# A change to a kernel

A Trainium2 kernel in raw Bass. Each change is traced through the code before it is run; then its result is given, and at the end why.

## The inputs

From the reference program:

~~~python
D_MODEL = 1024
BATCH = 1
SEQ = 256
DEPTH = 2
GRID_W = 64
CTX_LEN = 256
Q_BLOCK = 128
ROPE_BASE = 10000.0
EPS = 1e-6
MLA_HEADS = 8
MLA_NOPE = 64
MLA_ROPE = 32
MLA_QK = MLA_NOPE + MLA_ROPE
MLA_V = 64
MLA_Q_RANK = 384
MLA_KV_RANK = 256
GQA_HEADS = 8
GQA_KV_HEADS = 2
GQA_GROUP = GQA_HEADS // GQA_KV_HEADS
GQA_DIM = 64
FOUR_GROUPS = 4
FOUR_GROUP_DIM = 128
FOUR_WIDTH = FOUR_GROUPS * FOUR_GROUP_DIM
D_FF = 2816
CONV_W = 3
N_BRANCH = 3
KV_COLS = MLA_KV_RANK + MLA_ROPE + 2 * GQA_KV_HEADS * GQA_DIM
Q_COLS = MLA_Q_RANK + GQA_HEADS * GQA_DIM
FOUR_START = KV_COLS + Q_COLS
GATE_START = FOUR_START + FOUR_WIDTH
IN_COLS = GATE_START + N_BRANCH * D_MODEL
A_HEADS = 8
A_HEAD_DIM = 64
A_WIDTH = A_HEADS * A_HEAD_DIM
DILATED_PATTERNS = ((128, 1), (512, 4), (2048, 16))
A_HALF_STEPS = 64
A_BLOCK = 64
REL_BUCKETS = 32
REL_MAX_DISTANCE = 1024
B_HEADS = 4
B_KEY_DIM = 128
B_VAL_DIM = 256
B_K_WIDTH = B_HEADS * B_KEY_DIM
B_V_WIDTH = B_HEADS * B_VAL_DIM
CHUNK = 32
def setup_inputs(seed=0):
    out = dict(first_inputs(seed))
    for name, value in second_inputs(seed + 1).items():
        if name != "x":
            out[name + "_2"] = value
    return out
def setup_inputs(seed=0):
    import zlib
    import numpy as np
    out = dict(_drawn_inputs(seed))
    spreads = {}
    factors = {'ctx': 2.968,
     'b_mod': 3.808,
     'g_norm1': 8.0,
     'g_norm2': 6.056,
     'g_cq': 8.0,
     'g_ckv': 8.0,
     'g_qn_mla': 8.0,
     'g_kn_mla': 8.0,
     'g_qn_gqa': 8.0,
     'g_kn_gqa': 8.0,
     'conv_b': 8.0,
     'gla_gate_up_2': 2.674,
     'gla_gate_bias_2': 7.741,
     'gla_norm_2': 28.764,
     'hgrn_lower_bounds_2': 8.0,
     'hgrn_norm_2': 25.542,
     'rel_bias_2': 8.0}
    for name, (base, spread) in spreads.items():
        noise = np.random.default_rng([zlib.crc32(name.encode()), seed]).standard_normal(out[name].shape)
        drawn = base * np.exp(spread * noise) if base else spread * noise
        out[name] = __import__('jax').numpy.asarray(drawn.astype(out[name].dtype))
    for name, factor in factors.items():
        out[name] = (out[name] * factor).astype(out[name].dtype)
    return out
~~~

## The kernel

This version passes the check below. Parts that the changes do not touch are left out, as marked.

~~~python
from contextlib import ExitStack
import concourse.bass as bass
import numpy as np
from concourse import mybir
F32 = mybir.dt.float32
F32R = mybir.dt.float32r
U32 = mybir.dt.uint32
ALU = mybir.AluOpType
ACT = mybir.ActivationFunctionType
AX = mybir.AxisListType
P = 128
D = 1024
KD = D // P
SEQ = 256
DEPTH = 2
# ... lines 16 to 26 left out
D_FF = 2816
KF = D_FF // P
MOD = 6 * D
MOD_TILES = MOD // P
# ... lines 31 to 46 left out
DEEPNORM_ALPHA = (2 * DEPTH) ** 0.25
# ... lines 48 to 55 left out
CHUNK8 = KD * COLS
WIDE = 512
WIDE_ROWS = CHUNK8 // WIDE
DOWN_ROWS = (4, 4, 4, 4, 3, 3)
AFTER_DOWN = tuple(WIDE * k for k in DOWN_ROWS[1:] + (WIDE_ROWS,))
OUT_PARTS = 3
GEMM_BANKS = 4
SHEET_ROWS = [109, 88, 109, 88, 52, DEPTH * MOD_TILES, 2 * KD]
T_TAP0, T_TAP1, T_G1, T_G2, T_CKV, T_CQ = 0, 44, 88, 96, 104, 106
# ... lines 65 to 70 stand in the diff
MOD_ROWS = 32 * (MOD_STRIPS - 1) + 2
MOD_DOUBLE, MOD_LAST, MOD_TURN, MOD_GATES = (), 22, 23, 32
MOD_FILLS = range(1, MOD_LAST + 1)
MOD_LATENT, MOD_HEAD = (2, 3), ((2, 0) * 4, (2, 0) * 3)
# ... lines 75 to 81 stand in the diff
        self.turn, self.made, self.reads = 0, 0, [0] * GEMM_BANKS
        self.loop = None
    def bank(self):
        b = self.turn % GEMM_BANKS
# ... lines 86 to 107 left out
class Tally:
    def __init__(self, sem):
        self.sem, self.n, self.loop = sem, 0, None
# ... lines 111 to 138 left out
def items_of(layer):
    return 4 if layer < DEPTH - 1 else 2
# ... lines 141 to 156 left out
    t, at = divmod(i, 16)
# ... lines 158 to 162 left out
def two_block_kernel(nc, a, out):
    ctx = ExitStack()
    with ctx:
        def sb(name, shape, dt=F32):
            return ctx.enter_context(nc.sbuf_tensor(name, shape, dt))
        def sem(name):
            return ctx.enter_context(nc.semaphore(name))
# ... lines 170 to 175 left out
        cols = sb("cols", [P, len(SHEET_ROWS), max(SHEET_ROWS)])
        g_rows = sb("g_rows", [P, DEPTH, 320])
        sil_c = sb("sil_c", [P, KD, 2])
        mod_t = sb("mod_t", [P, DEPTH, MOD_TILES, 2])
        mod_gain = sb("mod_gain", [P, DEPTH, 2, KD, 2])
# ... lines 181 to 184 left out
        gain_cols = sb("gain_cols", [P, DEPTH, 6])
# ... lines 186 to 196 left out
        def rows(n, at, words):
            start, region = [r for r in regions if r[0] <= at][-1]
            return region[0:n, at - start:at - start + words]
        def view(at, *shape):
            return shaped(rows(P, at, int(np.prod(shape))), shape)
# ... lines 202 to 215 left out
        sheets = view(X + 16000, len(SHEET_ROWS), P)
        first_rows = rows(MOD_ROWS, X + 8192, 2 * D)
        head_row = rows(MOD_ROWS, X + 15744, 8704).rearrange("p (a n) -> p a n", a=2)[:, :, 4096:4096 + COLS]
        wide_row = rows(MOD_ROWS, X + 24064, WIDE)
        first_w = [view(at, CHUNK8) for at in (SPLIT, SPLIT + SLOT, X + 16896, X + 21648,
                                               SPLIT + 2 * SLOT, SPLIT + 3 * SLOT, X + 12704, X + 2048)]
        onehot_sb = rows(BUCKETS, X + 20096, DIFFS)
        rel_sb = rows(BUCKETS, X + 20608, HEADS)
        lncount_sb = rows(HEADS, X + 20624, DIFFS)
        diff_sb = rows(HEADS, X + 21136, DIFFS)
# ... lines 226 to 247 left out
        gate_rows = rows(2 * KD, X + 17024, 512)
# ... lines 249 to 253 left out
        mT = view(X, KF, 512)
        mT_parts = (rounded("ffn_mid_coarse", X + KF * 512, KF, 512), rounded("ffn_mid_fine", X, KF, 512))
        conv_a, conv_v = view(X + 2 * KF * 512, 2, 512), view(X + 2 * KF * 512 + 1024, 2, 512)
        gate_b = [view(X + 18432, 2, D), view(X + 2 * KF * 512, 2, D)]
# ... lines 258 to 274 left out
        lrT = rows(2 * GATE_RANK, X + 24064, SEQ)
        up_sb = shaped(rows(2 * GATE_RANK, X + 16384, 2 * 512), (2, 512))
# ... lines 277 to 285 left out
        C_Q, C_K, C_G, C_V = 0, 1, 3, 5
        gate_dram = nc.dram_tensor("gate_rows", [2 * DEPTH, 2 * KD, P], F32, kind="Internal").ap()
        diff_dram = nc.dram_tensor("bias_by_distance", [HEADS, DIFFS], F32, kind="Internal").ap()
        first_loaded = sem("first_loaded")
# ... lines 290 to 295 stand in the diff
        bank_read = [sem(f"bank_read{i}") for i in range(GEMM_BANKS)]
        dve_done, act_done = sem("dve_done"), sem("act_done")
        banks_cleared = sem("banks_cleared")
        silu_ready, diff_ready, diff_saved = sem("silu_ready"), sem("diff_ready"), sem("diff_saved")
        mid_ready, mid_coarse = sem("mid_ready"), sem("mid_coarse")
        mod_ready, gates_saved, gates_loaded = sem("mod_ready"), sem("gates_saved"), sem("gates_loaded")
        x_done = sem("x_done")
        gains_ready, tables_ready, gqa_ready = sem("gains_ready"), sem("tables_ready"), sem("gqa_ready")
        roots_ready, xn_ready = sem("roots_ready"), sem("xn_ready")
        h_coarse, h_ready, act_coarse = sem("h_coarse"), sem("h_ready"), sem("act_coarse")
        h_half, h_even, odd_ready = sem("h_half"), sem("h_even"), sem("odd_ready")
        ukv_loaded, uq_loaded, dft_loaded = sem("ukv_loaded"), sem("uq_loaded"), sem("dft_loaded")
        raw_ready, sq_ready, ssh_ready = sem("raw_ready"), sem("sq_ready"), sem("ssh_ready")
        rsh_ready, nrm_ready = sem("rsh_ready"), sem("nrm_ready")
        scores_done, max_done, exp_done = sem("scores_done"), sem("max_done"), sem("exp_done")
        pT_done, pT_copied, biased = sem("pT_done"), sem("pT_copied"), sem("biased")
        conv_mid, silu_done, m_done = sem("conv_mid"), sem("silu_done"), sem("m_done")
        bias_loaded, up_cleared, up_loaded = sem("bias_loaded"), sem("up_cleared"), sem("up_loaded")
        tri_loaded, ln_loaded, ln_root = sem("tri_loaded"), sem("ln_loaded"), sem("ln_root")
        abs_ready, lng_ready, gate_ready = sem("abs_ready"), sem("lng_ready"), sem("gate_ready")
        d_ready, exps_ready = sem("d_ready"), sem("exps_ready")
        qe_ready, kd_ready, qd_ready = sem("qe_ready"), sem("kd_ready"), sem("qd_ready")
        span2_ready, span3_ready, crossed = sem("span2_ready"), sem("span3_ready"), sem("crossed")
        scan_read, o_sq, y_ready, turned_root = sem("scan_read"), sem("o_sq"), sem("y_ready"), sem("turned_root")
        f_ready, lb_ready, lb_diff = sem("f_ready"), sem("lb_ready"), sem("lb_diff")
        sums_ready, o_coarse, o_ready = sem("sums_ready"), sem("o_coarse"), sem("o_ready")
        out_saved, pool_piece = sem("out_saved"), sem("pool_piece")
# ... lines 323 to 332 left out
        def _(pe):
# ... lines 334 to 359 left out
            def evacuated(reads=None):
                for b in range(GEMM_BANKS):
                    if u.reads[b]:
                        pe.wait_ge(bank_read[b], u.reads_now(b) if reads is None else reads[b])
# ... lines 364 to 377 left out
            def transposes(ins, parts_in=P, width=P):
                ps = begin()
                for j, blk in enumerate(ins):
                    w = blk.shape[1]
                    mm = nc.tensor.transpose(ps[0:w, j * width:j * width + parts_in], blk, ident[0:parts_in, 0:parts_in])
                end(mm)
# ... lines 384 to 420 left out
            def latent_product(acts, t, w, k_rows, n, c0):
                ps = begin()
                for k in range(k_rows):
# ... lines 424 to 433 stand in the diff
                        mm = nc.tensor.matmul(ps[32 * k:32 * k + 2, 0:WIDE], sil_c[:, WIDE_ROWS * half + k, :], w[:, k, :],
                                              start=(half == 0), stop=(half == 1))
                end(mm)
                b = (u.turn - 1) % GEMM_BANKS
                first_copied[i] = (b, u.reads[b])
            def first_transposes(pair):
                b, n = first_copied[pair]
                pe.wait_ge(bank_read[b], n)
                transposes([first_rows[:, m * P:(m + 1) * P] for m in range(4 * pair, 4 * pair + 4)], parts_in=MOD_ROWS)
            def keep_busy(n):
                for _ in range(n):
                    nc.tensor.matmul(pb[7][:, 0:P], ident[:, :], ident[:, :], start=True, stop=True)
# ... lines 446 to 451 left out
            def mod_turn():
                b, n, pieces = mod_copied.pop()
                pe.wait_ge(bank_read[b], n)
                transposes(pieces, parts_in=MOD_ROWS)
# ... lines 456 to 477 left out
            def norm(nt, project=False):
                for t in range(nt):
                    if t == nt - 1 and not project:
                        keep_busy(11 if nt == 4 else 4)
                    xn_transposes(t)
                    if project and t == 1:
                        keep_busy(12)
# ... lines 485 to 500 left out
            def gain_transposes():
                pe.wait_ge(late_loaded, 16 * LATE_LOADS)
                for l in range(DEPTH):
                    ps = begin()
                    for j, (kind, which) in enumerate(GAIN_AT):
                        at, d = GAIN_AT[kind, which], GQA_DIM if which else MLA_QK
# ... lines 507 to 540 left out
            def heads_prep(l):
# ... lines 542 to 554 left out
                evacuated()
                pe.wait_ge(ukv_loaded, 16 * (l + 1))
                following = products(*tiles[0])
                for s, (kind, t) in enumerate(tiles):
# ... lines 559 to 563 left out
                    if l and s + 1 == len(tiles):
                        mod_turn()
                        keep_busy(4)
                    mla_transposes(kind, t, raw[s % 2], copied)
                    gqa_transposes(kind, t)
            def attend(l):
                evacuated()
# ... lines 571 to 634 left out
            def gate_transposes(reads):
                evacuated(reads)
                ps = begin()
                for l in range(DEPTH):
# ... lines 639 to 666 left out
            def merge(l):
# ... lines 668 to 676 left out
                with pe.Fori(0, KD // 2) as i:
                    enter_loop(i, 12, 14, [3, 5, 3, 5], True)
                    for _ in range(2):
# ... lines 680 to 684 left out
                        evacuated(turned)
# ... lines 686 to 731 left out
            def ffn_down(l):
# ... lines 733 to 735 left out
                with pe.Fori(0, D // WIDE) as i:
                    enter_loop(i, nt, parts_n - 1 + nt, [1] * parts_n, True)
                    k0, accs = 0, []
                    for part, rows in enumerate(DOWN_ROWS):
                        w = split_weights(rows, WIDE)
                        pe.wait_ge(m_done, made + k0 + rows)
                        for t in range(nt):
                            if part == 0:
                                accs.append(begin())
                            mm = token_rows(accs[t][:, :], mT_parts, k0, t, w, rows, WIDE, part == 0, part == parts_n - 1)
# ... lines 746 to 749 left out
                        k0 += rows
                    leave_loop(D // WIDE)
                seen[m_done].next(KF)
            pe.wait_ge(first_loaded, 16 * FIRST_LOADS)
# ... lines 754 to 771 stand in the diff
            first_turns(2, 0)
            first_turns(3, 0)
# ... lines 774 to 779 stand in the diff
            first_rows_of(0, 3, w, 0, 2)
            first_transposes(1)
            first_transposes(3)
            first_turns(0, 1)
# ... lines 784 to 792 left out
            for l in range(DEPTH):
# ... lines 794 to 798 left out
                keep_busy(6)
                attend(l)
                fourier(l)
                if l:
                    keep_busy(9)
                merge(l)
                mix_out(l)
                if l:
                    keep_busy(10)
                norm(items_of(l))
                keep_busy(18 if l else 9)
                ffn_up(l)
                ffn_down(l)
            def turn_x(updates_of, idle):
                for t in range(2):
                    keep_busy(idle[t])
# ... lines 815 to 817 left out
                keep_busy(idle[2])
                evacuated()
# ... lines 820 to 871 left out
            def scan_out(V, v, banks, scored):
                evacuated(scored)
# ... lines 874 to 931 left out
            evacuated()
# ... lines 933 to 995 left out
        def _(act):
# ... lines 997 to 1003 left out
            act.dma_start(sheets[0:KD, C_SHEET, :], a["c"][0].rearrange("(k p) -> k p", p=P)).then_inc(first_loaded, 16)
            act.dma_start(sheets[KD:2 * KD, C_SHEET, :], a["c_ctx"].rearrange("(k p) -> k p", p=P)).then_inc(first_loaded, 16)
# ... lines 1006 to 1011 left out
            def skip(n=1):
                for _ in range(n):
                    u.bank()
                    u.event()
# ... lines 1016 to 1022 left out
            def evacuated():
                for b in range(GEMM_BANKS):
                    if u.reads[b]:
                        act.wait_ge(bank_read[b], u.reads_now(b))
            def seen_next(s, by=1):
                act.wait_ge(s, seen[s].next(by))
            def copy_out(dst, m=P, n=512):
                b, ps = take()
                read(nc.scalar.copy(dst, ps[0:m, 0:n]), b)
            def split(size, loads=1, ahead=0):
                s, v = ring.next(loads)
                act.wait_ge(landed[s], v)
                act.wait_ge(gemm_done, u.made_now() + ahead)
                p = coarse.n % PAIRS
                nc.scalar.copy(w_co[:, p, 0:size], raw_w[:, s, 0:size]).then_inc(coarse_ready, 1)
                coarse.next()
# ... lines 1039 to 1044 left out
            def coarse_of(dst):
                b, ps = take()
                n = dst.shape[1] * dst.shape[2]
                nc.scalar.copy(dst, ps[:, 0:n].rearrange("p (k t) -> p k t", k=dst.shape[1])).then_inc(act_coarse, 1)
            mod_halves, mod_rows = [0], [0]
            def mod_turn():
                skip()
# ... lines 1052 to 1075 left out
            def norm(l, second, nt, updates):
# ... lines 1077 to 1082 left out
                for t in range(nt):
# ... lines 1084 to 1100 left out
                    skip()
                    if not second:
                        if t == nt - 1:
                            split(CHUNK8)
                        if t >= 1:
                            copy_out(proj[:, t - 1, 0:COLS], n=COLS)
                if not second:
                    copy_out(proj[:, nt - 1, 0:COLS], n=COLS)
                if second:
                    seen[h_even].next()
# ... lines 1111 to 1116 stand in the diff
                b, ps = take()
                for j in range(2):
                    k = 4 * half + j
                    m = nc.scalar.activation(affine[:, t % 2, k, :], ps[:, j * P:(j + 1) * P], ACT.Identity,
# ... lines 1121 to 1128 left out
                skip()
# ... lines 1130 to 1132 left out
            def first_norm():
# ... lines 1134 to 1136 left out
                skip()
                act.wait_ge(ctx_loaded, 16)
                squares_of_x([2, 3])
                settle()
# ... lines 1141 to 1146 stand in the diff
                half_norm(0, 1)
                half_norm(1, 1)
                u.event()
                half_norm(2, 1)
# ... lines 1151 to 1158 left out
            def project(l):
                spans, (at, tail) = wide_spans(l), tail_span(l)
                sizes = [CHUNK8 if width == WIDE else WIDE_ROWS * width for _, width in spans]
                for j, (c, width) in enumerate(spans):
# ... lines 1163 to 1170 left out
                    for t, m in wide_tiles(l, c, width):
                        if t % 2 == 0:
                            copy_out(proj[:, t, c:c + m], n=m)
                        else:
                            skip()
                if tail:
                    for t in range(items_of(l)):
                        if t % 2 == 0:
                            copy_out(proj[:, t, at:AT_GATE], n=tail)
                        else:
                            skip()
            def latent_roots(l):
                full = items_of(l)
                sqrt_table()
                evacuated()
# ... lines 1186 to 1199 left out
            def gain_columns():
                act.wait_ge(gains_ready, 1)
                for l in range(DEPTH):
# ... lines 1203 to 1211 left out
            def latents(l):
                full = items_of(l)
                for t in range(4):
# ... lines 1215 to 1217 left out
                    for k in range(2):
                        mm = nc.scalar.activation(latkv[:, k, t * P:(t + 1) * P], ps[:, k * P:(k + 1) * P], ACT.Identity,
                                                  scale=cols[:, 2 * l, T_CKV + k:T_CKV + k + 1])
                    read(mm, b)
                    if t < full:
                        skip()
                if l == 0:
                    gain_columns()
            def heads_prep(l):
                tiles = prep_tiles(l)
                def raw_of(s):
                    kind, t = tiles[s]
                    dst = raw[s % 2]
                    if kind == "q":
                        for half in range(2):
                            b, ps = take()
                            read(nc.scalar.copy(dst[:, half * 384:(half + 1) * 384], ps[:, 0:384]), b)
                            act.wait_ge(bank_read[b], u.reads_now(b))
                        return
                    rv = dst.rearrange("p (h d) -> p h d", h=HEADS)
# ... lines 1238 to 1252 left out
                def roots_of(kind):
                    seen_next(ssh_ready)
                    for which in range(2):
                        heads, d = (GQA_HEADS_OF[kind], GQA_DIM) if which else (HEADS, MLA_QK)
                        scale, e = (1.0 / d, 0) if kind == "k" else (1.0, 1 + which)
                        m = nc.scalar.activation(small[:, 16 + 8 * which:16 + 8 * which + heads],
                                                 small[:, 8 * which:8 * which + heads],
                                                 ACT.Sqrt, scale=scale, bias=eps[:, e:e + 1])
                        if which:
# ... lines 1262 to 1264 left out
                def turned_mla(kind, t):
                    gain = 2 * int(kind == "k") + int(t < ROPED_TILES)
                    for h0 in range(0, HEADS, 4):
                        dst = kT[:, h0:h0 + 4, t * P:(t + 1) * P] if kind == "k" else qT[t][:, 0, h0:h0 + 4, :]
                        b, ps = take()
                        read(nc.scalar.activation(dst[0:MLA_QK], ps[0:MLA_QK, :].rearrange("p (h t) -> p h t", h=4), ACT.Identity,
                                                  scale=gain_cols[0:MLA_QK, l, gain:gain + 1]), b)
                def turned_gqa(kind, t):
                    def copy(dst, src):
                        if t < ROPED_TILES:
                            return nc.scalar.copy(dst, src)
                        gain = 4 + int(kind == "k")
                        return nc.scalar.activation(dst, src, ACT.Identity, scale=gain_cols[:, l, gain:gain + 1])
# ... lines 1278 to 1295 left out
            def attend(l):
# ... lines 1297 to 1303 left out
                def closing(p):
# ... lines 1305 to 1308 left out
                    elif l == 0 and p == MOD_GATES:
                        skip()
                heads_loop(16 * items_of(l), pr, prT, lambda i: 512 if i < 32 else 256, None, mod_half,
                           MOD_FILLS if l == 0 else (), after, True, MOD_DOUBLE if l == 0 else (), closing)
            def heads_loop(heads, p_sb, pT_sb, keys_of, s_in, fill, fills, after, scaled=False, doubles=(), closing=None):
# ... lines 1314 to 1333 left out
                for p in range(pairs + 3):
# ... lines 1335 to 1343 left out
                    if 2 <= p < pairs + 2:
                        skip()
# ... lines 1346 to 1370 left out
            def merge(l):
                n = items_of(l) * P
                act.wait_ge(gates_saved, 16)
                with act.Fori(0, KD // 2) as i:
# ... lines 1375 to 1377 left out
                    for f in range(2):
# ... lines 1379 to 1387 left out
                        skip(3)
                    for c in (u, ring, coarse):
                        c.leave(KD // 2)
            def mix_out(l):
                for c in range(D // WIDE):
# ... lines 1393 to 1395 left out
                    skip(items_of(l))
            def ffn_up(l):
                ns = items_of(l) // 2
                n = items_of(l) * P
                def middle(acc, j, c):
                    b, ps = take()
                    nc.scalar.activation(acc[:, j, 0:n], ps[:, 0:n], ACT.Identity,
                                         scale=cols[:, 2 * l, bass.ds(c + T_TAP1, 1)],
                                         bias=cols[:, 2 * l + 1, bass.ds(c + T_CONVB, 1)]).then_inc(conv_mid, 1)
                    return b, u.reads_now(b)
                def pair(f, used):
# ... lines 1407 to 1413 left out
                    for j in range(2):
                        middle(conv_v, j, f + j + KF)
# ... lines 1416 to 1426 left out
                seen[mid_ready].next(KF)
            def ffn_down(l):
                nt = items_of(l)
                parts_n = len(DOWN_ROWS)
                with act.Fori(0, D // WIDE) as i:
# ... lines 1432 to 1438 left out
                    skip(nt)
                    for c in (u, ring, coarse):
                        c.leave(D // WIDE)
            seen[mid_ready].next()
            copy_out(cols[:, C_SHEET, 0:2 * KD], n=2 * KD)
# ... lines 1444 to 1459 stand in the diff
                if l:
                    norm(l, 0, 4, updates)
                project(l)
# ... lines 1463 to 1479 left out
            def features_out(func, dst, scale=1.0):
                for j in range(2):
                    b, ps = take()
                    read(nc.scalar.activation(dst(j), ps[:, 0:SEQ], func, scale=scale), b)
            def features(func, dst, scale=1.0, following=CHUNK8):
                split(following)
                features_out(func, dst, scale)
            def tokens_out(dst):
                for t in range(2):
                    copy_out(dst[:, t, :], n=COLS)
            def tokens(dst):
                split(CHUNK8)
                tokens_out(dst)
            open_banks = []
            def rows_half(half, dst):
# ... lines 1495 to 1499 left out
                for t in range(2):
                    act.wait_ge(gemm_done, u.event())
                    b = open_banks[t - 2]
                    read(nc.scalar.copy(dst[:, t, :], pb[b][:, :]), b)
            def scan_scores(d):
                skip()
# ... lines 1506 to 1559 left out
            copy_out(lrT, 2 * GATE_RANK, SEQ)
            for dst in (qaT, kaT):
                for c in range(2):
                    features(ACT.Copy, lambda j: dst[:, 2 * c + j, :])
# ... lines 1564 to 1566 left out
            skip(2 * B_HEADS)
# ... lines 1568 to 1681 left out
        def _(dve):
# ... lines 1683 to 1693 left out
            def skip(n=1):
                for _ in range(n):
                    u.bank()
                    u.event()
# ... lines 1698 to 1707 left out
            def evacuated():
                for b in range(GEMM_BANKS):
                    if u.reads[b]:
                        dve.wait_ge(bank_read[b], u.reads_now(b))
            def seen_next(s, by=1):
                dve.wait_ge(s, seen[s].next(by))
            def copy_out(dst, m=P, n=512):
                b, ps = take()
                read(nc.vector.tensor_copy(dst, ps[0:m, 0:n]), b)
# ... lines 1717 to 1745 left out
            def mod_out(unit, l, c, n):
                b, ps = made(unit)
                at = slice(2 * c, 2 * (c + n))
                bias = cols[:, 5, l * MOD_TILES + 2 * c:l * MOD_TILES + 2 * (c + n)]
# ... lines 1750 to 1778 left out
            def other_gains(reads):
                copy_out(gate_rows, 2 * KD)
# ... lines 1781 to 1785 left out
            def gains(l, second, k0=0, n=KD):
                sec, g = (4, T_G2) if second else (1, T_G1)
                gain = cols[:, 2 * l, g + k0:g + k0 + n].rearrange("p (k s) -> p k s", s=1).to_broadcast([P, n, 2])
# ... lines 1789 to 1791 left out
            def xn_of(t, dst=None):
                dst = xn[:, t % 2, :] if dst is None else dst
                nc.vector.tensor_scalar(dst, x_tok[:, t, :], small[:, 8 + t:9 + t], None, ALU.mult).then_inc(xn_ready, 1)
# ... lines 1795 to 1797 left out
            def norm(l, second, nt):
                used = []
                if second:
                    units = []
                    for t in range(nt):
                        skip()
# ... lines 1804 to 1823 left out
                skip()
            def norm_out(l, t, second, used, unit=None):
                if unit is None:
                    skip()
# ... lines 1828 to 1833 left out
                if t >= 1 and not second:
                    skip()
# ... lines 1836 to 1856 left out
            def half_norm(t, half, between=None):
                skip()
# ... lines 1859 to 1871 left out
                if between:
                    between()
# ... lines 1874 to 1884 left out
                dve.wait_ge(bank_read[b], u.reads_now(b))
                return gains(0, 0, 4 * half, 4)
            def first_norm():
                first_gains(0).then_inc(gain_half, 1)
# ... lines 1889 to 1894 stand in the diff
                nc.vector.memset(small[:, 95:96], 0.0).then_inc(diff_ready, 1)
                norm_begin(2, 4)
                for t in range(2, 4):
# ... lines 1898 to 1903 stand in the diff
                mod_out(later(), 0, 2, 2)
                first_gains(1).then_inc(mod_ready, 1)
                dve.wait_ge(mod_ready, 1)
                half_norm(0, 1)
# ... lines 1908 to 1910 left out
                u.event()
                half_norm(3, 1)
                first_copy(1, u.event())
# ... lines 1914 to 1919 stand in the diff
                for j, (c, width) in enumerate(spans):
                    fine(sizes[j])
                    u.event()
# ... lines 1923 to 1928 left out
                    for t, m in wide_tiles(l, c, width):
                        if t % 2 == 1:
                            copy_out(proj[:, t, c:c + m], n=m)
                        else:
                            skip()
                if tail:
                    for t in range(items_of(l)):
                        if t % 2 == 1:
                            copy_out(proj[:, t, at:AT_GATE], n=tail)
                        else:
                            skip()
            def latent_begin(l):
                full = items_of(l)
                evacuated()
# ... lines 1943 to 1957 left out
            def latents(l):
                full = items_of(l)
                used = []
                def turned(t):
                    skip()
                    if t < full:
                        b, ps = take()
                        for k in range(3):
                            m = nc.vector.tensor_scalar(latq[:, k, t * P:(t + 1) * P], ps[:, k * P:(k + 1) * P],
                                                        cols[:, 2 * l, T_CQ + k:T_CQ + k + 1], None, ALU.mult)
# ... lines 1968 to 1982 left out
                if l == 0:
                    skip(DEPTH)
            def heads_prep(l):
                tiles = prep_tiles(l)
                def sums_of(kind):
                    for which in range(2):
                        heads, d = (GQA_HEADS_OF[kind], GQA_DIM) if which else (HEADS, MLA_QK)
                        seen_next(sq_ready)
                        m = nc.vector.tensor_reduce(small[:, 8 * which:8 * which + heads],
                                                    squared[which][:, 0:heads * d].rearrange("p (h d) -> p h d", h=heads),
                                                    AX.X, ALU.add)
                        if which:
# ... lines 1995 to 1997 left out
                def rotate(dst, src, table, heads, half):
# ... lines 1999 to 2003 left out
                    step(nc.vector.tensor_tensor(dst(0), ra[:, :, 0, :], rb[:, :, 1, :], ALU.subtract))
                    return nc.vector.tensor_tensor(dst(1), ra[:, :, 1, :], rb[:, :, 0, :], ALU.add)
# ... lines 2006 to 2028 left out
                skip(2)
# ... lines 2030 to 2032 left out
                for s, (kind, t) in enumerate(tiles):
                    roped = t < ROPED_TILES
                    sums_of(kind)
                    if s + 1 < len(tiles):
                        skip(2)
                    fills = [half_units() for _ in range(MOD_HEAD[l][s])]
                    last_turn = turn_unit() if l and s + 1 == len(tiles) else None
                    skip(2)
# ... lines 2041 to 2141 left out
            def fourier(l):
                times = items_of(l) // 2 * FOUR_GROUPS
                fine(SLOT)
                for j in range(times + 1):
                    if j < times:
                        skip()
# ... lines 2148 to 2156 left out
            def merge(l):
                n = items_of(l) * P
                dve.wait_ge(o_ready, 8 * l + 2 * items_of(l))
                with dve.Fori(0, KD // 2) as i:
# ... lines 2161 to 2163 left out
                    for f in range(2):
# ... lines 2165 to 2173 left out
                        for br in range(3):
                            b, ps = take()
                            dve.wait_ge(bank_read[sigmoids[br][0]], sigmoids[br][1])
                            dst = tmp[:, br - 1, 0:n] if br else y
                            read(nc.vector.tensor_tensor(dst, sg[:, br, 0:n], ps[:, 0:n], ALU.mult), b)
                            dve.wait_ge(bank_read[b], u.reads_now(b))
                            if br:
                                link(nc.vector.tensor_tensor(y, y, dst, ALU.add))
# ... lines 2182 to 2210 left out
            def ffn_up(l):
                ns = items_of(l) // 2
                n = items_of(l) * P
                def taps(f, acc, j):
# ... lines 2215 to 2218 left out
                    link(nc.vector.scalar_tensor_tensor(out=a_s[:, :, 1:SEQ], in0=u_s[:, :, 0:SEQ - 1],
                                                        scalar=cols[:, 2 * l, bass.ds(f + T_TAP0, 1)],
                                                        in1=a_s[:, :, 1:SEQ], op0=ALU.mult, op1=ALU.add))
                    read(nc.vector.scalar_tensor_tensor(out=a_s[:, :, 0:SEQ - 1], in0=u_s[:, :, 1:SEQ],
                                                        scalar=cols[:, 2 * l + 1, bass.ds(f + T_TAP2, 1)],
                                                        in1=a_s[:, :, 0:SEQ - 1], op0=ALU.mult, op1=ALU.add), b)
                    return b
                def pair(f):
# ... lines 2227 to 2230 left out
                    for j in range(2):
                        b = taps(f + j + KF, conv_v, j)
# ... lines 2233 to 2250 left out
            def ffn_down(l):
# ... lines 2252 to 2254 left out
                for c in range(D // WIDE):
                    u.turn = turn
                    for part in range(parts_n):
                        if c == D // WIDE - 1 and part == parts_n - 1:
                            fine_elsewhere(AFTER_DOWN[part] if l < DEPTH - 1 else KD * P)
# ... lines 2260 to 2265 left out
                    for t in range(nt):
                        b, ps = take()
                        add_to_x(1, t, c * WIDE, t // 2, b, ps, t)
                        if c == D // WIDE - 1 and l < DEPTH - 1 and 1 <= t <= 2:
# ... lines 2270 to 2274 left out
            for j, e in enumerate((EPS, MLA_QK * EPS, GQA_DIM * EPS, LN_EPS)):
                step(nc.vector.memset(eps[:, j:j + 1], e))
            nc.vector.memset(small[:, 95:96], 0.0).then_inc(mid_ready, 1)
            nc.vector.memset(gain_cols[:, :, :], 1.0).then_inc(gains_ready, 1)
# ... lines 2279 to 2292 stand in the diff
            for l in range(DEPTH):
                if l:
                    norm(l, 0, 4)
                project(l)
# ... lines 2297 to 2314 left out
            def chunk(following=CHUNK8, units=2):
                fine(following)
                skip(units)
# ... lines 2318 to 2394 left out
            def scan_gated(V, gain0, gates, bufs=norm_bufs[0]):
                osb = bufs[0]
                seen_next(o_sq)
                for un in range(GROUP * V // P):
                    o = osb[:, un * SEQ:(un + 1) * SEQ]
                    step(nc.vector.scalar_tensor_tensor(out=o, in0=o, scalar=cols[:, 4, gain0 + un:gain0 + un + 1],
# ... lines 2401 to 2466 left out
            nc.vector.tensor_tensor(lbv[:, 0, :], cols[:, 4, T_LB + C_HEADS:T_LB + 2 * C_HEADS], cols[:, 4, T_LB:T_LB + C_HEADS],
# ... lines 2468 to 2472 left out
            for d in range(2):
                for h in range(B_HEADS):
                    b, ps = take()
                    at = T_GATE_BIAS + d * B_HEADS + h
                    read(nc.vector.tensor_scalar(gate_ab[:, d, h, :], ps[:, 0:SEQ], cols[:, 4, at:at + 1], None, ALU.add), b)
# ... lines 2478 to 2523 left out
            skip(4)
            dve.wait_ge(tri_loaded, 16)
            settle()
            for scan in range(4):
# ... lines 2528 to 2536 left out
                if grp == 0:
                    skip(2)
# ... lines 2539 to 2549 left out
            def forget(g):
                c = c_in[g % 2]
                evacuated()
# ... lines 2553 to 2581 left out
            for g in range(C_GROUPS):
# ... lines 2583 to 2585 left out
                if more:
# ... lines 2587 to 2589 left out
                    skip(2)
                    fine(CHUNK8)
                    evacuated()
# ... lines 2593 to 2595 left out
                    skip(4)
# ... lines 2597 to 2609 left out
                if gates:
                    skip(2)
                    chunk()
                    forget(g + 2)
            out_tail(1, lambda: c_norm(C_GROUPS - 1), rest, None)
        @block.gpsimd
        def _(pool):
            loads = [0]
# ... lines 2618 to 2639 stand in the diff
            assert loads[0] == OTHER_LOADS, loads
            def late_load(dst, src):
                pool.dma_start(dst, src).then_inc(late_loaded, 16)
            def late_loads():
# ... lines 2644 to 2646 left out
                for l in range(DEPTH):
# ... lines 2648 to 2677 left out
            for l in range(DEPTH):
# ... lines 2679 to 2688 left out
                if l == 0:
                    pool.wait_ge(late_loaded, 16 * LATE_LOADS)
                for j, kind in enumerate(("q", "k")):
                    for table, rope, which, d in ((rope_mla, rope_m, 0, ROPE), (rope_gqa, rope_g, 1, GQA_DIM)):
                        at = GAIN_AT[kind, which] + (0 if which else NOPE)
# ... lines 2694 to 2706 left out
                if l == 0:
                    pool.wait_ge(mod_ready, 2)
                    pool.dma_start(gate_dram.rearrange("c r n -> r c n"),
                                   gate_rows.rearrange("r (c n) -> r c n", c=2 * DEPTH)).then_inc(gates_saved, 16)
# ... lines 2711 to 2722 left out
                made = KF * l
# ... lines 2724 to 2732 left out
                with pool.Fori(0, KF - 1) as i:
# ... lines 2734 to 2737 left out
                pool.wait_ge(mid_coarse, made + KF)
                fine(KF - 1)
# ... lines 2740 to 2762 left out
        def _(sp):
            n = [0]
            kinds = {"mm": gemm_done, "fine": fine_ready}
            def load(pieces):
                if n[0] >= RING:
                    kind, v = slot_release[n[0] - RING]
                    sp.wait_ge(kinds[kind], v)
                fill(n[0] % RING, pieces)
                n[0] += 1
# ... lines 2772 to 2781 left out
            def stream(times, slots, pieces_of):
                first = n[0]
                for j in range(slots):
                    load(pieces_of(0, j))
# ... lines 2786 to 2792 left out
            def chunks(w, start, end):
                for c in range(start, end, COLS):
                    load([w[:, :, c:min(c + COLS, end)]])
# ... lines 2796 to 2814 left out
            for l in range(DEPTH):
# ... lines 2816 to 2849 left out
                rows = np.cumsum((0,) + DOWN_ROWS).tolist()
# ... lines 2851 to 2894 left out
    half, exact = BUCKETS // 2, BUCKETS // 4
# ... lines 2896 to 2931 left out
~~~

## The check

Each version is built for the chip and then run in the instruction-level simulator with its race detector on. The run must end, and the outputs must be finite and agree with the reference within bounds. A version can fail by a data race, a semaphore race, a deadlock, NaN or inf, wrong values, a read of memory that it has not written, or a refusal by the build. The simulator fills memory that was never written with NaN and refuses most reads of bytes that still belong to an earlier tile. The race detector takes semaphore waits and drains, with what follows from them, as order. Queue order serves between TensorE's matmuls and transposes, except in the row-tile case below; on another engine it does not order a compute instruction's write after an earlier compute instruction's read, whatever the distance. It also counts as data races, when nothing orders them, two engines on one PSUM bank and 32-partition quadrant, reads included; two matmuls from different row tiles of one tiling mode into one bank and quadrant; and two Pool instructions in which different Q7 cores both read or both write the same 16 partitions, the cores being counted from each operand's start partition. A wait on an engine's compute instruction covers its earlier compute instructions. Most reads of SBUF or PSUM bytes last written under another tensor's name are refused, padding included.

## Change 1, to the kernel above

~~~diff
--- before.py
+++ after.py
@@ -65,6 +65,7 @@
 T_TAP2, T_CONVB = 0, 44
 T_GATE_BIAS, T_GLA, T_HGRN, T_LB = 0, 8, 16, 28
 C_SHEET = len(SHEET_ROWS) - 1
+EARLY_SHEETS, OTHER_SHEETS = (0, 5), (1, 2, 3, 4)
 FIRST_MOD = 2 * D // COLS
 MOD_CHUNKS = MOD // COLS
 MOD_STRIPS = 4
@@ -75,7 +76,7 @@
 MOD_LATER = (12, 14, 16, 18)
 MOD_ORDER = [(0, c) for c in range(FIRST_MOD, MOD_CHUNKS, 2)]
 MOD_ORDER += [(1, c) for c in range(0, MOD_CHUNKS, 2) if c not in MOD_LATER] + [(1, c) for c in MOD_LATER]
-FIRST_LOADS, OTHER_LOADS, LATE_LOADS = 3, 24, 11
+FIRST_LOADS, EARLY_LOADS, OTHER_LOADS, LATE_LOADS = 3, 7, 17, 11
 X_UPDATES = 24
 class Units:
     def __init__(self):
@@ -290,6 +291,7 @@
         x_loaded, ctx_loaded, loaded, late_loaded = sem("x_loaded"), sem("ctx_loaded"), sem("loaded"), sem("late_loaded")
         landed = [sem(f"weights_landed{i}") for i in range(RING)]
         first_landed = [sem(f"first_landed{i}") for i in range(FIRST_MOD)]
+        early_loaded = sem("early_loaded")
         gain_half, first_read = sem("gain_half"), sem("first_read")
         coarse_ready, fine_ready = sem("coarse_ready"), sem("fine_ready")
         gemm_done = sem("gemm_done")
@@ -424,10 +426,15 @@
                     mm = nc.tensor.matmul(ps[:, 0:n], acts[:, k, t * P:(t + 1) * P], w[:, k, c0:c0 + n],
                                           start=(k == 0), stop=(k == k_rows - 1))
                 end(mm)
-            def first_product(i):
+            def sheet_transposes(which):
+                for s in which:
+                    transposes([sheets[0:SHEET_ROWS[s], s, :]], parts_in=SHEET_ROWS[s])
+            def first_product(i, between=0):
                 ps = begin()
                 for half in range(2):
                     c = 2 * i + half
+                    if half:
+                        keep_busy(between)
                     pe.wait_ge(first_landed[c], 16)
                     w = first_w[c].rearrange("p (k n) -> p k n", k=WIDE_ROWS)
                     for k in range(WIDE_ROWS):
@@ -754,18 +761,20 @@
             pe.wait_ge(banks_cleared, GEMM_BANKS)
             transposes([sheets[0:2 * KD, C_SHEET, :]], parts_in=2 * KD)
             pe.wait_ge(silu_ready, 1)
-            first_product(0)
-            pe.wait_ge(loaded, 16 * OTHER_LOADS)
-            for s in range(C_SHEET):
-                transposes([sheets[0:SHEET_ROWS[s], s, :]], parts_in=SHEET_ROWS[s])
+            pe.wait_ge(early_loaded, 16 * EARLY_LOADS)
+            sheet_transposes(EARLY_SHEETS)
+            keep_busy(3)
+            first_product(0, 2)
+            keep_busy(6)
             first_transposes(0)
-            first_product(2)
+            first_product(2, 4)
             first_transposes(2)
             for t in range(2):
                 first_turns(t, 0)
+            pe.wait_ge(loaded, 16 * OTHER_LOADS)
             ps = begin()
             end(nc.tensor.matmul(ps[0:HEADS, 0:DIFFS], rel_sb, onehot_sb, start=True, stop=True))
-            keep_busy(3)
+            keep_busy(14)
             w = split_weights(WIDE_ROWS, WIDE)
             seen_next(h_ready)
             first_rows_of(0, 0, w)
@@ -774,6 +783,8 @@
             for t in (1, 2):
                 seen_next(h_ready)
                 first_rows_of(0, t, w)
+                if t == 1:
+                    sheet_transposes(OTHER_SHEETS)
             first_product(1)
             first_product(3)
             seen_next(h_ready)
@@ -1111,6 +1122,9 @@
                     seen[h_ready].next()
                 else:
                     seen[h_ready].next(nt)
+            def copy_sheets(which):
+                for s in which:
+                    copy_out(cols[:, s, 0:SHEET_ROWS[s]], n=SHEET_ROWS[s])
             def half_norm(t, half):
                 if t >= 2:
                     act.wait_ge(h_ready, 4 * half + t - 1)
@@ -1141,6 +1155,7 @@
                 roots_of_x(2, 4)
                 half_norm(2, 0)
                 half_norm(3, 0)
+                copy_sheets(OTHER_SHEETS)
                 split(CHUNK8)
                 skip(4)
                 act.wait_ge(mod_ready, 1)
@@ -1444,16 +1459,14 @@
             evacuated()
             nc.scalar.activation(sil_c[:, :, :], cols[:, C_SHEET, 0:2 * KD].rearrange("p (s k) -> p k s", s=2),
                                  ACT.Silu).then_inc(silu_ready, 1)
+            copy_sheets(EARLY_SHEETS)
             act.wait_ge(x_loaded, 16)
             squares_of_x(range(2))
             settle()
             act.wait_ge(gains_ready, 1)
             roots_of_x(0, 2)
-            skip()
-            for s in range(C_SHEET):
-                copy_out(cols[:, s, 0:SHEET_ROWS[s]], n=SHEET_ROWS[s])
-            skip(3)
             split(CHUNK8)
+            skip(4)
             first_norm()
             updates = 0
             for l in range(DEPTH):
@@ -1889,6 +1902,7 @@
                 dve.wait_ge(gain_half, 1)
                 half_norm(0, 0, lambda: fine(CHUNK8))
                 half_norm(1, 0)
+                dve.wait_ge(loaded, 16 * OTHER_LOADS)
                 b, ps = take()
                 read(nc.vector.tensor_tensor(diff_sb, ps[0:HEADS, 0:DIFFS], lncount_sb, ALU.add), b)
                 dve.wait_ge(bank_read[b], u.reads_now(b))
@@ -1898,6 +1912,7 @@
                     xn_of(t, xn_first[t])
                 half_norm(2, 0)
                 half_norm(3, 0)
+                skip(len(OTHER_SHEETS))
                 fine(CHUNK8)
                 first_row(1)
                 first_row(3)
@@ -1914,6 +1929,7 @@
                 fine(CHUNK8)
                 u.event()
                 first_copy(3, u.event())
+                evacuated()
             def project(l):
                 spans, (at, tail) = wide_spans(l), tail_span(l)
                 sizes = [CHUNK8 if width == WIDE else WIDE_ROWS * width for _, width in spans]
@@ -2279,14 +2295,13 @@
             skip()
             def first_row(i):
                 copy_out(first_rows[:, i * WIDE:(i + 1) * WIDE], MOD_ROWS, WIDE)
+            skip(len(EARLY_SHEETS))
+            evacuated()
             first_row(0)
             dve.wait_ge(x_loaded, 16)
             norm_begin(0, 2)
             for t in range(2):
                 xn_of(t, xn_first[t])
-            skip(C_SHEET)
-            evacuated()
-            dve.wait_ge(loaded, 16 * OTHER_LOADS)
             mod_out(later(), 0, 0, 2)
             first_row(2)
             first_norm()
@@ -2618,22 +2633,27 @@
             def load(dst, src):
                 pool.dma_start(dst, src).then_inc(loaded, 16)
                 loads[0] += 1
+            def sheet_rows(sheet, at, ap, n):
+                return sheets[at:at + n, sheet, :], ap.rearrange("(k p) -> k p", p=P)
             def rows(sheet, at, ap, n):
-                load(sheets[at:at + n, sheet, :], ap.rearrange("(k p) -> k p", p=P))
+                load(*sheet_rows(sheet, at, ap, n))
+            def even_sheet(l):
+                return [sheet_rows(2 * l, at, ap, n) for at, ap, n in (
+                    (T_TAP0, a["conv_w"][l, 0], 2 * KF), (T_TAP1, a["conv_w"][l, 1], 2 * KF), (T_G1, a["g_norm1"][l], KD),
+                    (T_G2, a["g_norm2"][l], KD), (T_CKV, a["g_ckv"][l], 2), (T_CQ, a["g_cq"][l], 3))]
+            dst, src = sheet_rows(5, 0, a["b_mod"].rearrange("l n -> (l n)"), DEPTH * MOD_TILES)
+            pool.dma_start(dst, src).then_inc(early_loaded, 16)
+            for dst, src in even_sheet(0):
+                pool.dma_start(dst, src).then_inc(early_loaded, 16)
+            for dst, src in even_sheet(1):
+                load(dst, src)
             for l in range(DEPTH):
-                rows(2 * l, T_TAP0, a["conv_w"][l, 0], 2 * KF)
-                rows(2 * l, T_TAP1, a["conv_w"][l, 1], 2 * KF)
-                rows(2 * l, T_G1, a["g_norm1"][l], KD)
-                rows(2 * l, T_G2, a["g_norm2"][l], KD)
-                rows(2 * l, T_CKV, a["g_ckv"][l], 2)
-                rows(2 * l, T_CQ, a["g_cq"][l], 3)
                 rows(2 * l + 1, T_TAP2, a["conv_w"][l, 2], 2 * KF)
                 rows(2 * l + 1, T_CONVB, a["conv_b"][l], 2 * KF)
             rows(4, T_GATE_BIAS, a["gla_gate_bias_2"].rearrange("e d n -> (e d n)"), 8)
             rows(4, T_GLA, a["gla_norm_2"][0], 8)
             rows(4, T_HGRN, a["hgrn_norm_2"][0], C_HEADS)
             rows(4, T_LB, a["hgrn_lower_bounds_2"].rearrange("e n -> (e n)"), 2 * C_HEADS)
-            rows(5, 0, a["b_mod"].rearrange("l n -> (l n)"), DEPTH * MOD_TILES)
             load(onehot_sb, a["c_onehot"])
             load(rel_sb, a["rel_bias_2"])
             load(lncount_sb, a["c_lncount"])
~~~

### Trace

1. Hunks, in order.
   - Constants: `EARLY_SHEETS = (0, 5)`, `OTHER_SHEETS = (1, 2, 3, 4)`. `OTHER_LOADS` drops from 24 to 17, and `EARLY_LOADS = 7` is new.
   - Semaphore `early_loaded` is added.
   - PE: `sheet_transposes`, plus `between` in `first_product`, which runs `keep_busy` into `pb[7]`.
   - PE start: sheets 0 and 5 go before `first_product(0)`, the `loaded` wait goes before the bias matmul, and the fillers change.
   - PE: sheets 1 to 4 follow `first_rows_of(0, 1, w)`.
   - ACT: `copy_sheets`, called late for sheets 1 to 4 and early for 0 and 5. `split(CHUNK8)` now stands before `skip(4)`.
   - DVE: a `loaded` wait before `diff_sb`; skips of 4 and 2; `evacuated()` before `first_row(0)`; `evacuated()` at the end of `first_norm`.
   - Pool: the loads are reordered over two semaphores.

2. Load counts. `early_loaded` gets one load for `b_mod` and six for `even_sheet(0)`, so 7 loads and 112, which is what PE waits for. `loaded` gets six for `even_sheet(1)`, two for each of two layers, four rows of sheet 4, and `onehot_sb`, `rel_sb`, `lncount_sb`. That is 6 + 4 + 4 + 3 = 17, and the assert holds. Each wait asks for the full total, so mixed partial completions of several DMAs cannot meet it early.

3. Are sheets 0 and 5 whole when transposed? Sheet 0 has 44 + 44 + 8 + 8 + 2 + 3 = 109 rows, as `SHEET_ROWS[0]` says. Sheet 5 has `DEPTH * MOD_TILES` = 96. All come under `early_loaded`. Sheets 1 to 4 are transposed after PE's `loaded` wait, which stands before the bias matmul. Both groups are complete.

4. Unit order at the start, counting from 0.
   - PE: C sheet 0, sheet 0 is 1, sheet 5 is 2, `first_product(0)` is 3, `first_transposes(0)` is 4, `first_product(2)` is 5, `first_transposes(2)` is 6.
   - ACT: copies 0, 1 and 2, then `skip(4)` for 3 to 6.
   - DVE: `skip()`, `skip(2)`, `first_row(0)` on 3, `mod_out` on 4, `first_row(2)` on 5, then unit 6 in `first_norm`.
   - The lists agree on banks: 3 mod 4 is bank 3 and unit 4 is bank 0.

5. Does `mod_out` read `cols[:, 5]`, and `gains` read `cols[:, 0]`, after ACT wrote them? The DVE `evacuated()` before `first_row(0)` waits on the banks of units 0 to 2, whose reads are those ACT copies. The move of that wait covers sheets 0 and 5. `diff_sb` reads `lncount_sb` after the new DVE `loaded` wait. `rel_sb` and `onehot_sb` come after PE's wait.

6. Now the moved `split`. Before, ACT ran `skip()`, six `copy_out`, `skip(3)`, then `split(CHUNK8)`. After, it runs `split(CHUNK8)` and only then `skip(4)`. The body is `act.wait_ge(landed[s], v)`, `act.wait_ge(gemm_done, u.made_now() + ahead)`, then `nc.scalar.copy(w_co[:, p, 0:size], ...)`.
   `skip` runs `u.event()`, and `rows_half` uses `act.wait_ge(gemm_done, u.event())` for the next unit, so `made_now()` is the number of units counted so far. Its body is left out, but this is how the printed lines use it.
   - Before: 1 + 1 + 6 + 3 = 11 units, so `first_product(0)` and `first_product(2)` were both done.
   - After: 3 units, namely the C sheet, sheet 0 and sheet 5. `first_product(0)` is the fourth and `first_product(2)` the sixth.

7. Does that wait guard anything at the first split? `first_w` puts chunks 0, 1, 4 and 5 at `SPLIT`, `SPLIT + SLOT`, `SPLIT + 2 * SLOT` and `SPLIT + 3 * SLOT`. `first_product(i)` reads chunks `2 * i` and `2 * i + 1`, so product 0 reads the first two slots and product 2 the other two. Products 1 and 3 read chunks at `X + ...`, and they run after `split_weights` output is in use.
   The layout of `w_co` is left out. The name `SPLIT`, `SLOT` as the size given to `fine`, and two products kept out of that area exactly because they run after the first split, all fit `w_co` and its fine partner sharing those four slots. With `p = coarse.n % PAIRS` = 0, the copy then writes one slot which holds chunk 0, or at another arrangement a chunk of product 2.

8. Could another wait on ACT cover the reads? Between the sheet copies and `split` ACT waits for `x_loaded` and `gains_ready` and does `squares_of_x`, `settle`, `roots_of_x`. `x_loaded` is an input load; `gains_ready` is raised by an early DVE memset of `gain_cols`. Neither depends on `first_product(0)`.
   `landed[s]` is a ring load on SP, and the printed `load` waits only once `n[0] >= RING`, so the first is not gated by a product. `copy_sheets(EARLY_SHEETS)` takes only units 1 and 2.
   PE for its part reaches `first_product(0)` after `keep_busy(3)` and waits for `first_landed[c]` alone. It does not wait for `fine_ready` until `split_weights`.

9. So the ACT write into slot 0 and PE's `w[:, k, :]` read of the same slot have no semaphore between them, in either direction. Separate engines have no program order; the Trainium skill's architecture page says they synchronise only through semaphores. The lost wait is a race on every schedule, even if the copy happens late in simulated time.

10. DVE's `fine(CHUNK8)` inside `half_norm(0, 0, ...)` still comes after `first_row(2)`, which takes product 2. Both products are over there, so only ACT's half lost its cover.

11. The late sheets. PE runs them after `first_rows_of(0, 1, w)` and before `first_product(1)`; ACT copies them after `half_norm(3, 0)`; DVE skips four there. Four units use banks 0 to 3 once each. The event position of the row groups lies partly in unprinted lines of `first_norm`, so the count is not fully followed. DVE's last `evacuated()` covers the `cols` sheets 1 to 4 for its later readers.

12. `keep_busy` writes only `pb[7]`, while `first_product` uses `ps` among banks 0 to 3. Its inserted matmul starts and stops its own group in another bank, so the open accumulation keeps its bits.

13. Weighing: the counts, sheets and banks close. The early `split` drops the wait on `first_product(0)` and `first_product(2)` while it writes the area whose slots they read. The unprinted definition of `w_co` is the one reservation. The forecast is a data race in SBUF between the ACT copy and PE's read of the first weights.

Verdict before the run: it fails with a data race (chance of passing: 13 in 100).

### Result

The version failed with a data race.

~~~text
RaceCondition: Single-core race (core 0)
WRITE(weights_coarse_49) without proper synchronization with prior op READ(region1) which is PE instruction #7, but this WRITE is only synchronized with PE instructions through #3.
Prior Instruction I-81 :  PE Matmult wait:S[first_landed0]>=16 out=[dt.float32@bank3_set:[[512, 2], [1, 512]]] in=[dt.float32@region1_set:[[9216, 128], [1, 512]], dt.float32@sil_c_set:[[16, 128], [1, 2]]] start_tensor_calc=True stop_tensor_calc=False tile_size=(128, 32) tile_position=(0, 0) 
Current Instruction I-8845 : ACT TensorCopy wait:S[gemm_done]>=3 out=[dt.float32r@weights_coarse_49_set:[[4608, 128], [1, 2048]]] in=[dt.float32@region0_set:[[4608, 128], [1, 2048]]]  update:S[coarse_ready]++1
~~~

## Trying a fix

Steps 6 and 9 found this: the ACT write to `weights_coarse_49` waits for `gemm_done>=3`, reaching PE #3, while the prior PE read of `region1` is #7, in `first_product(0)`. Counting `skip(4)` before `split(CHUNK8)` restores cover over both early products.

~~~diff
--- before.py
+++ after.py
@@ -1466,6 +1466,6 @@
             act.wait_ge(gains_ready, 1)
             roots_of_x(0, 2)
+            skip(4)
             split(CHUNK8)
-            skip(4)
             first_norm()
             updates = 0
~~~

The wait becomes `gemm_done>=7`, past units 3 and 5, the two products that read the shared slots. Unit 6 needs DVE's `first_row(2)`, whose root inputs ACT makes before the split, so no wait cycle appears. Unit totals stay the same. The main risk is a second fault hidden so far: sheets 1 to 4 stay in `sheets` longer, and unprinted writes to that area or event counts could clash. Chance of passing: 80 in 100.

The patched version passed the check.

The pass confirms that this placement of `split(CHUNK8)` closes the fault; the patched version was not run on a chip. It cures by real order, but more than the read of `first_product(0)` needs: `first_transposes(2)`, unit 6, reads `first_rows`, no weight slot. It gives up the change's early split. The try's "whose root inputs" is loose: `first_row(2)` only copies a bank, and it is the `norm_begin(0, 2)` call before it on DVE that reads the roots. That product 2 shares bytes with this copy rests on the left-out `w_co` layout.

## Why change 1 failed

The rule that decides the case comes from the message and the skill: engines are ordered only by semaphores, so a wait on a count covers no later unit. Before the change, 1 + 1 + 6 + 3 = 11 units were counted ahead of this `split`, and both early products were among them. On a chip the copy could overwrite weights still being read, since nothing orders the copy after that read; not run there.

The trace in hindsight. The cause was reached. Steps 6 and 9 decided it, with the three counted units against the fourth that is `first_product(0)`.

Step 13 is wider than the evidence in "drops the wait on `first_product(0)` and `first_product(2)` while it writes the area whose slots they read": both units did lose their cover, but the message shows an overlap with the first product alone. The patched version waits for both, so its pass does not settle step 7's "at another arrangement a chunk of product 2".

Step 7 rested on the left-out layout of `w_co`, guessed from names; the message confirms an overlap through `weights_coarse_49` and `region1`. Step 6 inferred the left-out `made_now()`, confirmed by `gemm_done>=3`. Step 11 stayed open on unprinted parts; the pass raises no fault there.

To carry over. When a change moves a call whose semaphore wait is computed from a running unit count across `skip` or `copy_out` calls, recount the value it now waits for, and check that this wait or another still orders the write after every earlier use of the bytes it overwrites.
